# A change to a kernel

A Trainium2 kernel in Tile. Each change is traced through the code before it is run; then its result is given, and at the end why.

## The inputs

From the reference program:

~~~python
D_MODEL = 1024
BATCH = 1
SEQ = 512
DEPTH = 1
CHUNK = 64
Q_BLOCK = 128
ROPE_THETA = 500000.0
EPS = 1e-6
NEG = -1e30
MLA_HEADS = 8
MLA_Q_LORA = 384
MLA_KV_LORA = 256
MLA_NOPE = 64
MLA_ROPE = 32
MLA_V = 64
DSA_HEADS = 8
DSA_HEAD_DIM = 64
DSA_ROT = DSA_HEAD_DIM // 4
IDX_HEADS = 8
IDX_DIM = 64
IDX_ROT = IDX_DIM // 4
DSA_TOPK_MAX = 256
N_GROUPS = 8
EXPERTS_PER_GROUP = 4
N_EXPERTS = N_GROUPS * EXPERTS_PER_GROUP
EXPERT_FF = 256
TOPK_IN_GROUP = 2
IN_SIZES = (
    MLA_Q_LORA,
    MLA_KV_LORA,
    MLA_ROPE,
    DSA_HEADS * DSA_HEAD_DIM,
    DSA_HEADS * DSA_HEAD_DIM,
    DSA_HEADS * DSA_HEAD_DIM,
    IDX_HEADS * IDX_DIM,
    IDX_DIM,
    IDX_HEADS,
    D_MODEL,
    D_MODEL,
)
IN_WIDTH = sum(IN_SIZES)
DEPTH_2 = 2
HEAD_DIM = 128
ROT_DIM = HEAD_DIM // 4
DIL_PAIRS = ((128, 1), (512, 4), (2048, 16))
N_GROUPS_2 = len(DIL_PAIRS)
A_HEADS = D_MODEL // HEAD_DIM
A_WIDTH = A_HEADS * HEAD_DIM
A_QKV = N_GROUPS_2 * A_WIDTH
B_KEY = 128
B_VAL = 128
def setup_inputs(seed=0):
    out = dict(first_inputs(seed))
    for name, value in second_inputs(seed + 1).items():
        if name != "x":
            out[name + "_2"] = value
    return out
def setup_inputs(seed=0):
    import zlib
    import numpy as np
    out = dict(_drawn_inputs(seed))
    spreads = {}
    factors = {'mla_q_norm_g': 3.529,
     'mla_kv_norm_g': 2.89,
     'b_router_group': 4.009,
     'b_router_expert': 4.466,
     'q_gain_a_2': 8.0,
     'k_gain_a_2': 8.0,
     'mem_norm_gain_2': 8.0,
     'mem_q_gain_2': 8.0,
     'mem_k_gain_2': 8.0,
     'o_gain_b_2': 8.0}
    for name, (base, spread) in spreads.items():
        noise = np.random.default_rng([zlib.crc32(name.encode()), seed]).standard_normal(out[name].shape)
        drawn = base * np.exp(spread * noise) if base else spread * noise
        out[name] = __import__('jax').numpy.asarray(drawn.astype(out[name].dtype))
    for name, factor in factors.items():
        out[name] = (out[name] * factor).astype(out[name].dtype)
    return out
~~~

## The kernel

This version passes the check below. Parts that the changes do not touch are left out, as marked.

~~~python
import itertools
import math
from contextlib import ExitStack
import numpy as np
import concourse.bass as bass
import concourse.tile as tile
from concourse import mybir
from concourse.bass import ds
F32 = mybir.dt.float32
F32R = mybir.dt.float32r
BF = mybir.dt.bfloat16
I32 = mybir.dt.int32
U8 = mybir.dt.uint8
AF = mybir.ActivationFunctionType
OP = mybir.AluOpType
# ... lines 16 to 22 left out
NS = 64
def _units_k(w, kk):
    K, N = w.shape
    return np.ascontiguousarray(w.reshape(K // (128 * kk), kk, 128, N).transpose(0, 2, 1, 3))
def _units_n(w):
    K, N = w.shape
# ... lines 29 to 31 left out
def _rope_tables(n, half):
    inv = (THETA ** (-np.arange(half, dtype=np.float64) * 2.0 / (2 * half))).astype(np.float32)
    ang = (np.arange(n, dtype=np.float32)[:, None] * inv[None, :]).astype(np.float32).astype(np.float64)
# ... lines 35 to 37 left out
def _constants():
    c = {}
    c["ident"] = np.eye(128, dtype=np.float32)
# ... lines 41 to 45 left out
    c["iota"] = np.broadcast_to(np.arange(128, dtype=np.float32), (128, 128)).copy()
# ... lines 47 to 54 left out
    rows = np.concatenate([cosk.T, cosk.T, -sink.T, sink.T], 0) * sc
    tb[:64, 0] = sc
    tb[64:, 0] = rows
    tb[:64, 1] = rows
# ... lines 59 to 70 left out
    inv = (THETA ** (-np.arange(0, 32, 2, dtype=np.float64) / 32)).astype(np.float32)
# ... lines 72 to 78 left out
def layout(I):
# ... lines 80 to 108 left out
    wr = np.concatenate([f("w_router_group")[0], f("w_router_expert")[0]], 1)
    L["w_r"] = _units_k(wr, 8)[0]
# ... lines 111 to 127 left out
    for hp in range(4):
        hs = slice(2 * hp, 2 * hp + 2)
# ... lines 130 to 149 left out
    pos = f("positions_2")[0]
    L["pos"] = np.concatenate([pos.reshape(4, 128).T, pos.reshape(128, 4)], 1)
# ... lines 152 to 159 left out
    L["rows"] = np.concatenate([f("final_norm_g"),
                                f("q_gain_a_2")[0][:, :32].reshape(-1), f("k_gain_a_2")[0][:, :32].reshape(-1)])
    L.update(_constants())
    return {n: np.ascontiguousarray(a) for n, a in L.items()}
V_MIX, V_QN, V_KVN, V_A, V_B, V_MA, V_MB = 0, 8, 11, 13, 21, 29, 37
V_QG, V_KG, V_OG, V_MQ, V_MK, V_L0, V_L1, V_FFN, V_FIN = 45, 48, 51, 52, 54, 56, 64, 72, 80
N_VEC = 88
# ... lines 167 to 173 stand in the diff
        ap, name = self.plan[i]
        pool, tag, n = self.lanes[name][:3]
        if tag == "h":
            raw = [pool.tile([128, 512], F32, name="hraw", tag=tag, bufs=16) for _ in range(2)]
            for k in range(2):
                self.nc.sync.dma_start(raw[k], ap[:, k, :])
        else:
            raw = pool.tile([128] + list(ap.shape[1:]), F32, name=name + "raw", tag=tag, bufs=n)
            self.nc.sync.dma_start(raw, ap)
        self.raw.append(raw)
    def _split(self, i):
        nc, raw = self.nc, self.raw[i]
        pool, _, _, tag, n, every = self.lanes[self.plan[i][1]]
        self.raw[i] = None
        if not tag:
            self.done.append([raw[k] if isinstance(raw, list) else raw[:, k, :] for k in range(2)])
            return
        hi = pool.tile(list(raw.shape), F32R, name=tag + "hi", tag=tag + "hi", bufs=n)
        lo = pool.tile(list(raw.shape), F32R, name=tag + "lo", tag=tag + "lo", bufs=n)
        nc.scalar.activation(hi, raw, AF.Copy)
        self.count[tag] = self.count.get(tag, 0) + 1
        eng = nc.gpsimd if every and self.count[tag] % every == 0 else nc.vector
        eng.tensor_tensor(lo, raw, hi.bitcast(F32), OP.subtract)
        self.done.append((hi, lo))
    def _held(self, tag, upto):
        n = 0
        for j in range(self.pos, upto):
            _, raw, _, part, _, _ = self.lanes[self.plan[j][1]]
            n += raw == tag and (not part or j >= len(self.done))
            n += bool(part) and tag in (part + "hi", part + "lo")
        return n
    def advance(self):
        moved = True
        while moved:
            moved = False
            i, d = len(self.raw), len(self.done)
            if i < min(self.pos + self.ahead, len(self.plan)) and self.plan[i][1] in self.lanes:
                _, raw, raws, _, _, _ = self.lanes[self.plan[i][1]]
# ... lines 212 to 218 stand in the diff
                    moved = True
    def get(self):
        i = self.pos
        self.advance()
        self.pos += 1
        r = self.done[i]
        self.done[i] = None
        return r
    def rows(self, n):
        out = []
        for _ in range(n):
# ... lines 230 to 236 stand in the diff
BESIDE = ((0, 1), (1, 1))
BESIDE_B = (2, 1)
BEST = {3: 9, 2: 12, 1: 15}
FIRST = "mmmmmmmmmmmmxxxxhhh"
SHARES = ((48, dict(m=12, x=4, h=3, p=5, q=5, w=3, t=4)), (160, dict(m=12, x=4, h=3, p=5, q=5, w=3)),
          (176, dict(m=12, x=4, h=3)), (192, dict(m=12, h=3)))
MR = 12
def _dealt():
    out, due = list(FIRST), {}
    for end, shares in SHARES:
        total = sum(shares.values())
        while len(out) < end:
            for k, n in shares.items():
                due[k] = due.get(k, 0.0) + n / total
            k = max(shares, key=lambda z: due[z])
            due[k] -= 1.0
            out.append({"w": "v"}.get(k, k))
    return out
def build(tc, A, out, dbg=None):
# ... lines 256 to 258 left out
    V, S, G, T = nc.vector, nc.scalar, nc.gpsimd, nc.tensor
    cst = ctx.enter_context(tc.tile_pool(name="cst", bufs=1))
    wp = ctx.enter_context(tc.tile_pool(name="wp", bufs=1))
    xp = ctx.enter_context(tc.tile_pool(name="xp", bufs=1))
    ps = ctx.enter_context(tc.tile_pool(name="ps", bufs=1, space=PSUM))
    dr = ctx.enter_context(tc.tile_pool(name="dr", bufs=1, space=bass.MemoryType.DRAM))
# ... lines 265 to 270 left out
    def otp():
        return ps.tile([128, 512], F32, name="oT", tag="oT", bufs=1)
    def tap(name, ap, i=None):
        if name in dbg:
            d = dbg[name] if i is None else dbg[name][i]
            nc.sync.dma_start(d, ap)
    def load(pool, name, shape, dtype=F32):
        t = pool.tile(shape, dtype, name="c_" + name)
        nc.sync.dma_start(t, A[name])
        return t
    ident = load(cst, "ident", [128, 128])
# ... lines 282 to 284 left out
    def vec(c, n=1):
        return vecs[:, c:c + n]
    def rsq(pool, ss, n, name="rs", eps=None, ring=""):
        m = ss.shape[1]
        t = pool.tile([128, 4], F32, name=name + "a", tag="rsqa" + ring, bufs=2)
        r = pool.tile([128, 4], F32, name=name, tag="rsq" + ring, bufs=3)
        if eps is None:
            V.tensor_scalar(t[:, :m], ss, 1.0 / n, EPS, OP.mult, OP.add)
        elif eps.shape[1] == 1:
            V.tensor_scalar(t[:, :m], ss, 1.0 / n, eps, OP.mult, OP.add)
        else:
            V.scalar_tensor_tensor(t[:, :m], ss, 1.0 / n, eps, op0=OP.mult, op1=OP.add)
        G.tensor_tensor(r[:, :m], t[:, :m], mhalf[:, :m], OP.pow)
        return r
    def mm3(p, a, b, start, stop):
        T.matmul(p, a[0], b[0], start=start, stop=False)
        T.matmul(p, a[0], b[1], start=False, stop=False)
        T.matmul(p, a[1], b[0], start=False, stop=stop)
    def split(pool, src, tag, bufs, scale=None):
        n = src.shape[1]
        hi = pool.tile([128, n], F32R, name=tag + "h", tag=tag, bufs=bufs)
        lo = pool.tile([128, n], F32R, name=tag + "l", tag=tag, bufs=bufs)
        if scale is None:
            S.activation(hi, src, AF.Copy)
            V.tensor_tensor(lo, src, hi.bitcast(F32), OP.subtract)
        else:
            S.activation(hi, src, AF.Copy, scale=scale)
            V.scalar_tensor_tensor(lo, src, scale, hi.bitcast(F32), op0=OP.mult, op1=OP.subtract)
        return hi, lo
    def row_scale(pool, xs, n=1024):
        ss = pool.tile([128, 8], F32, name="ss", tag="ss", bufs=2)
        for c, x in enumerate(xs):
            junk = pool.tile([128, 1280], F32, name="junk", tag="PT", bufs=2)
            S.activation(junk[:, :n], x, AF.Square, accum_out=ss[:, c:c + 1])
        return rsq(pool, ss[:, :len(xs)], n)
    def transposed(xs, gain, pool, tag, bufs, nk=8, banks=(), tps=None, more=None, before=None):
        w = 128 * len(xs)
        tps = tps or [bank() for bank in banks]
        for c, x in enumerate(xs):
            if before:
                before(c)
            for k, tp in enumerate(tps):
                T.transpose(tp[:, c * 128:c * 128 + 128], x[:, k * 128:k * 128 + 128], ident)
        res = []
        for k in range(nk):
            if k < len(tps):
                tp = tps[k]
            else:
                tp = (more or tpp)()
                for c, x in enumerate(xs):
                    T.transpose(tp[:, c * 128:c * 128 + 128], x[:, k * 128:k * 128 + 128], ident)
# ... lines 336 to 341 left out
        V.scalar_tensor_tensor(t, t, EPS, t, op0=OP.mult, op1=OP.mult)
        return t
    def norm_tiles(pool, r, combed):
        R = memp.tile([128, 4], F32, name="R", tag="R", bufs=1)
        V.tensor_copy(R, r[:, :4])
        RB = memp.tile([128, 512], F32, name="RB", tag="RB", bufs=1)
        p = tpp()
        for c in range(4):
            T.matmul(p[:, c * 128:c * 128 + 128], R[:, c:c + 1].to_broadcast([128, 128]), ident, start=True, stop=True)
        S.activation(RB, p, AF.Copy)
        nrm.update(R=R, RB=RB, E=eps_of(R, "E"))
        if combed:
            RC = memp.tile([128, 4], F32, name="RC", tag="RC", bufs=1)
            for c in range(4):
                jk = pool.tile([128, 128], F32, name="hjk", tag="hjk", bufs=1)
                V.tensor_tensor_reduce(jk, RB[:, c::4], ident, 1.0, 0.0, OP.mult, OP.add, RC[:, c:c + 1])
            nrm.update(RC=RC, EC=eps_of(RC, "EC"))
    def run(c):
        return slice(c * 128, c * 128 + 128)
    def comb(c):
        return slice(c, None, 4)
    def memory_steps(ws, mT, consume, banks):
        p = [bank() for bank in banks]
        for u in range(4):
            w = ws.rows(1)
            for k in range(2):
                for c in range(2):
                    kk = 2 * u + k
                    mm3(p[c], tuple(z[:, run(c)] for z in mT[kk]), w[k], kk == 0, kk == 7)
                    if kk < 7:
# ... lines 372 to 375 left out
    def natural_wide(ws, hT, N, consume, banks):
        w = ws.rows(4)
        pp = [bank() for bank in banks]
        for k in range(8):
            for c in range(4):
                mm3(pp[c][:, :N], tuple(z[:, run(c)] for z in hT[k]), w[k], k == 0, k == 7)
        for c in range(4):
            consume(c, pp[c][:, :N])
    def natural_steps(ws, hT, N, consume, nunits=4, toks=run, banks=None):
        w = ws.rows(nunits)
        nk = len(w)
        for c in range(hT[0][0].shape[1] // 128):
# ... lines 388 to 395 left out
    def natural(*args, **kw):
        for _ in natural_steps(*args, **kw):
            pass
    def columns_steps(ws, hT, n, consume, nk=8):
        for j in range(n):
            hi, lo = ws.get()
            p = acc()
            w = hT[0][0].shape[1]
# ... lines 404 to 409 left out
    def columns(*args, **kw):
        for _ in columns_steps(*args, **kw):
# ... lines 412 to 417 left out
    def pump(steps, n=None):
        if n != 0:
            for i, _ in enumerate(steps):
                if i + 1 == n:
                    return
    def xtile(name):
        return xp.tile([128, 1024], F32, name=name, tag="xn", bufs=4)
    def rows_plan(ap):
        return [ap[i] for i in range(ap.shape[0])]
    plan1 = []
    for n in ("w_cq", "w_ckv", "w_qi"):
        plan1 += rows_plan(A[n])
    plan1 += rows_plan(A["w_uq"])[:4] + [A["w_uk"][0]] + rows_plan(A["w_uv"])
    plan1 += rows_plan(A["w_uq"])[4:] + [A["w_uk"][1]]
    for n in ("w_qb", "w_kb", "w_vb"):
        plan1 += rows_plan(A[n])
# ... lines 434 to 466 left out
    ws = Stream(nc, [(ap, "w") for ap in plan1 + kv0] + moe_u + plan2, ahead=3)
# ... lines 468 to 473 left out
    def softmax_tile(pool, pieces, W, tag, bufs=3):
# ... lines 475 to 481 left out
        S.activation(pt, pt, AF.Exp, bias=st[:, 0:1], scale=-1.0, accum_out=st[:, 2:3])
# ... lines 483 to 485 left out
    def swap_rope(pool, dst, src, tab, nh, half, eng, tag):
        a = pool.tile([128, nh, 2 * half], F32, name="ra", tag=tag + "a", bufs=1)
        b = pool.tile([128, nh, 2 * half], F32, name="rb", tag=tag + "b", bufs=1)
        bc = lambda ap: ap[:, None, :].to_broadcast([128, nh, ap.shape[1]])
# ... lines 490 to 493 left out
    def outproj(yT, xs, view, after=None):
# ... lines 495 to 497 left out
        for n in range(2):
            pp = [acc(), acc(), scp(), scp()]
            for u in range(nk // 2):
                hi, lo = ws.get()
                for c in range(4):
                    for k in range(2):
                        kk = 2 * u + k
# ... lines 505 to 575 left out
    def head_norm(pool, p, nh, tag, bufs, eps=None, ring=""):
# ... lines 577 to 585 left out
    memp = ctx.enter_context(tc.tile_pool(name="memp", bufs=1))
    hp_ = ctx.enter_context(tc.tile_pool(name="hp", bufs=1))
    c1 = ExitStack()
    ph = c1.enter_context(tc.tile_pool(name="ph1", bufs=1, reuse_waits="tile"))
    def chunk(tag, bufs, dtype=F32, pool=None, shape=None):
        return (pool or ph).tile(shape or [128, 512], dtype, name=tag, tag=tag, bufs=bufs)
# ... lines 592 to 596 left out
        ws.ahead = ahead
        ws.advance()
    ws.ahead = 8
# ... lines 600 to 603 left out
    R, RB = nrm["R"], nrm["RB"]
# ... lines 605 to 652 left out
    def rope_heads(c, p, nh, scale, tag, bufs, dup=False):
# ... lines 654 to 663 left out
    natural(ws, hT, 320, use_ckv, banks=(scp, otp, acc, acc))
# ... lines 665 to 677 left out
        for pr in range(4):
# ... lines 679 to 725 left out
    done = set()
    def bests(at, anchor):
        for i in (3, 2, 1):
            if BEST[i] <= at and i not in done and mbs[i] is not None:
                done.add(i)
# ... lines 731 to 733 left out
    def use_uv(c, p):
        t = chunk("v", 4)
        S.activation(t, p, AF.Copy, scale=0.5)
        va_.append(t)
    def attention_steps(prs, lhs, rhs, masks, vt, otag, obufs, res, beside):
        tiles = [(pr, i) for pr in prs for i in range(4)]
        col = [0, 512, 896, 1152]
        pts, oT, PT = {}, {}, {}
        def scores(pr, i):
            W = 128 * (i + 1)
            pp = [scp(), scp()] if beside else [None, None]
            for s in range(2):
                pp[s] = pp[s] or scp()
                a, b = lhs(2 * pr + s), rhs(2 * pr + s)
                T.matmul(pp[s][:, :W], a[:, i * 128:i * 128 + 128], b[:, :W], start=True, stop=True)
                if not beside:
                    pts[pr, s, i] = softmax_tile(ph, [(pp[s][:, :W], masks(i, W), 0)], W, "1", 4)
                    yield
            if beside:
                for s in range(2):
                    pts[pr, s, i] = softmax_tile(ph, [(pp[s][:, :W], masks(i, W), 0)], W, "1", 4)
                    yield
        def turn(pr, s, i):
            if i == 0:
                PT[pr, s] = ph.tile([128, 1280], F32, name="PT", tag="PT", bufs=2)
            pt = pts.pop((pr, s, i))
            tp = tpp()
            for j in range(i + 1):
                T.transpose(tp[:, j * 128:j * 128 + 128], pt[:, j * 128:j * 128 + 128], ident)
            for j in range(i + 1):
                q0 = col[j] + (i - j) * 128
                nc.any.tensor_copy(PT[pr, s][:, q0:q0 + 128], tp[:, j * 128:j * 128 + 128])
        def values(pr):
            o = otp()
            for j in range(4):
                w = 512 - 128 * j
                for s in range(2):
                    T.matmul(o[64 * s:64 * s + 64, j * 128:512],
                             vt[j][:, (2 * pr + s) * 64:(2 * pr + s) * 64 + 64], PT[pr, s][:, col[j]:col[j] + w],
                             start=j == 0, stop=j == 3)
            res.append(split(ph, o, otag, obufs))
        for n in range(len(tiles) + 1):
            if n < len(tiles):
                yield from scores(*tiles[n])
            if n:
                pr, i = tiles[n - 1]
                if i == 0 and n > 1:
                    values(pr - 1)
                    yield
                for s in range(2):
                    turn(pr, s, i)
# ... lines 785 to 791 left out
    def half_steps(hh):
        yield from columns_steps(ws, cqT, 4, lambda j, p: use_uq(4 * hh + j, p), nk=3)
        uk = ws.rows(1)
        for pr in (2 * hh, 2 * hh + 1):
            p = acc()
            for k in range(2):
                z0 = (pr % 2) * 128
# ... lines 799 to 801 left out
            for h in (2 * pr, 2 * pr + 1):
                t = chunk("k", 5)
                a, b = (slice(0, 64), slice(64, 128)) if h % 2 == 0 else (slice(64, 128), slice(0, 64))
                nc.any.tensor_copy(t[a], p[a])
                G.tensor_copy(t[b], kpeT[b])
# ... lines 807 to 809 left out
    pump(half_steps(0))
    natural(ws, ckvT, 512, use_uv, nunits=1)
# ... lines 812 to 814 left out
    with tc.manual_schedule(engines={mybir.EngineType.PE}):
        for n, _ in enumerate(att):
            pump(index, INDEX[n % 2])
            pump(fill, BESIDE[n >= 36][n % 2])
            bests(n // 4, last["softmax"])
        pump(fill)
    bests(99, last["softmax"])
    qbT = heads_T(qbn, "q", 5)
    kbT = roped_block(R, "k", 5)
    vb_, Rv = [], scaled(0.5)
    def use_vb(c, p):
        t = chunk("v", 4)
        S.activation(t, p, AF.Copy, scale=Rv[:, c:c + 1])
# ... lines 828 to 831 left out
    def part_a():
        for j in range(8):
            hi, lo = ws.get()
# ... lines 835 to 839 left out
            th = chunk("P1", 4)
            V.tensor_tensor(th, p, RB, OP.mult)
            S.activation(th, th, AF.Tanh, scale=0.5)
            yield
            hi, lo = ws.get()
# ... lines 845 to 852 left out
            V.scalar_tensor_tensor(t, th, 1.0, p, op0=OP.add, op1=OP.mult)
# ... lines 854 to 858 left out
    with tc.manual_schedule(engines={mybir.EngineType.PE}):
        for n, _ in enumerate(att):
            pump(fill, BESIDE_B[n % 2])
        pump(fill)
    def use_gb(j, p):
        t = chunk("o", 8)
        V.tensor_tensor(t, p, RB, OP.mult)
        S.activation(t, t, AF.Tanh, scale=0.5)
# ... lines 867 to 869 left out
    for j in range(8):
        hi, lo = ws.get()
# ... lines 872 to 874 left out
        V.scalar_tensor_tensor(sgb[j], sgb[j], 1.0, p, op0=OP.add, op1=OP.mult)
# ... lines 876 to 880 left out
    mo = c2.enter_context(tc.tile_pool(name="mo", bufs=1, reuse_waits="tile"))
    ws.lane("m", mo, "mraw", MR)
    ws.lane("h", hp_, "h", 3)
    ws.lane("t", mo, "mT", 4)
    ws.ahead = 45
    def bcast_row(pool, off, n, name, tag=None, bufs=1):
        t = pool.tile([128, n], F32, name=name, tag=tag or name, bufs=bufs)
        r = A["rows"]
        nc.sync.dma_start(t, bass.AP(tensor=r.tensor, offset=r.offset + off, ap=[[0, 128], [1, n]]))
        return t
    def hchunk(name, dtype=F32, shape=None):
        return hp_.tile(shape or [128, 512], dtype, name=name, tag="h", bufs=16)
    def big(name, tag, bufs):
        return mo.tile([128, 1024], F32, name=name, tag=tag, bufs=bufs)
    def kv_tiles():
        return (memp.tile([128, 1024], F32, name="kmT", tag="km", bufs=1),
                memp.tile([128, 1024], F32, name="vm", tag="vm", bufs=1))
    mT = mem_prep(mo)
    x1 = [xtile("x1") for _ in range(4)]
    xgs = [big("xg%d" % j, "xg%d" % j, 1) for j in range(2)]
# ... lines 901 to 912 stand in the diff
    nc.sync.dma_start(iota, A["iota"])
    trif = mo.tile([128, 512], F32, name="trif", tag="mkn", bufs=2)[:, :128]
    nc.sync.dma_start(trif, A["tri"])
    tri = mo.tile([128, 128], BF, name="tri")
# ... lines 917 to 922 stand in the diff
        return after
    x1v = x1d.rearrange("(c p) d -> c p d", p=128)
    sqh = square_half(mo, lambda: mo.tile([128, 512], F32, name="sqj", tag="mkn", bufs=2))
    x1T = []
    def x1_transpose(k):
        tp = tpp()
        for cc in range(4):
            T.transpose(tp[:, cc * 128:cc * 128 + 128], x1[cc][:, k * 128:k * 128 + 128], ident)
        if k >= 4:
            t = hchunk("x1T")
        elif k % 2 == 0:
            x1T2.append(memp.tile([128, 1024], F32, name="x1T", tag=("km", "vm")[len(x1T2)], bufs=1))
# ... lines 935 to 941 left out
        x1T.append(t)
# ... lines 943 to 950 left out
    outproj(yT, x1, xv, after_x1)
    if dbg.get("stop") == 1:
        for c in range(4):
            tap("x1", x1[c], c)
        c2.close()
        ctx.close()
        return
# ... lines 958 to 970 stand in the diff
    x1_transpose(5)
    pump(kv, ROUTER[0])
    x1_transpose(6)
    pump(kv, ROUTER[1])
# ... lines 975 to 999 stand in the diff
    gl, el = L[:, :, 0:8], L[:, :, 8:40]
    def first_max(src, n, name):
        m = small([4], name + "m")
        V.tensor_reduce(m, src, AX.X, OP.max)
        e = small([4, n], name + "e")
        V.tensor_tensor(e, src, bc(m[:, :, None], [4, n]), OP.is_equal)
        rev = bc(revi[:, None, :n] if n == 8 else revi[:, None, 4:8], [4, n])
        V.tensor_tensor(e, e, rev, OP.mult)
        f = small([4], name + "f")
# ... lines 1009 to 1025 stand in the diff
    ing = small([4, 4], "ing")
    V.tensor_reduce(ing, pe.rearrange("p c g e -> p c e g"), AX.X, OP.add)
    m1, o1 = first_max(ing, 4, "t")
# ... lines 1029 to 1039 stand in the diff
            T.matmul(ppos[:, i * 32:i * 32 + 32], tri if j == i else ones, both[:, j, :], start=j == 0, stop=j == i)
    for j in range(4):
        T.matmul(ppos[:, 128:160], ones, both[:, j, :], start=j == 0, stop=j == 3)
    pump(kv, ROUTER[5])
    t432 = small([4, 32], "t432")
    pos = []
    for z in range(2):
# ... lines 1047 to 1054 stand in the diff
        for v in range(2 * NS, 512, NS):
            V.tensor_scalar(b, src, v - 0.5, None, OP.is_ge)
            V.tensor_tensor(a, a, b, OP.add)
        return a
    zero8 = small([16], "zero8")
    V.memset(zero8, 0.0)
    def counts():
        n32 = steps(cntm, 32, "nx")
        nx = small([16], "nxp")
        V.tensor_reduce(nx, n32.rearrange("p (g e) -> p g e", e=2), AX.X, OP.max)
# ... lines 1065 to 1068 left out
        V.tensor_tensor(ofs, ofs, nx, OP.subtract)
        return nx, ofs, next_i
    def top_weights():
        ex = small([4, 8], "ex")
        V.tensor_tensor(ex, gl, bc(gm[:, :, None], [4, 8]), OP.subtract)
        S.activation(ex, ex, AF.Exp)
        wgp = small([4], "wgp")
        V.tensor_reduce(wgp, ex, AX.X, OP.add)
        V.reciprocal(wgp, wgp)
        e2 = small([4], "e2")
        V.tensor_tensor(e2, m2, m1, OP.subtract)
        S.activation(e2, e2, AF.Exp)
        rs = small([4], "rs2")
        V.tensor_scalar(rs, e2, 2.0, 2.0, OP.mult, OP.add)
        V.reciprocal(rs, rs)
# ... lines 1084 to 1103 stand in the diff
            pr = pos[z]
            if shift is not None:
# ... lines 1106 to 1113 stand in the diff
        p = otp()
        for h in range(2):
            for z in range(2):
                for i in range(4):
                    T.matmul(p[h * NS:h * NS + NS, :16 * n], R[z][:, i, :],
                             pay[z][:, i].rearrange("p (g e) n -> p e g n", e=2)[:, h],
                             start=z + i == 0, stop=z == 1 and i == 3)
        t = small([16, n], name, tag="slott%d" % n)
        V.tensor_copy(t, p[:, :16 * n].rearrange("p (g n) -> p g n", g=16))
        return t
    def slot_rows(t, n, name):
        f = small([n], name + "f")
        V.scalar_tensor_tensor(f, t[:, :, 0], 128.0, t[:, :, 1], op0=OP.mult, op1=OP.add)
        ix, ox = small([n], name + "i", I32), small([n], name + "o", I32)
        e = small([n], name + "e")
        V.tensor_scalar(e, f, 1.0, 4096.0, OP.is_lt, OP.mult)
        V.scalar_tensor_tensor(f, f, -128.0, e, op0=OP.add, op1=OP.add)
        V.tensor_copy(ox, f)
        V.tensor_scalar(e, f, 511.5, -512.0, OP.is_ge, OP.mult)
        V.tensor_tensor(ix, f, e, OP.add)
# ... lines 1134 to 1155 stand in the diff
            for k in range(4):
                T.transpose(tp[:, k * 128:k * 128 + 128], xg[:, (4 * q + k) * 128:(4 * q + k) * 128 + 128], ident)
            t = hchunk("xgt")
            V.tensor_tensor(t.rearrange("p (k n) -> p k n", k=4), tp.rearrange("p (k n) -> p k n", k=4),
                            vec(V_FFN + 4 * q, 4)[:, :, None].to_broadcast([128, 4, 128]), OP.mult)
            res += [t[:, k * 128:k * 128 + 128] for k in range(4)]
        return res
    sides = [slice(NS * e, NS * e + NS) for e in range(2)]
    def gate_up(get, X, p, us):
        for u in us:
            w = [get(), get()]
# ... lines 1167 to 1175 stand in the diff
    def turned(th):
        tp = tpp()
        for k in range(2):
            T.transpose(tp[:, k * 128:k * 128 + 128], th[:, k * 128:k * 128 + 128], ident)
        t = hchunk("hid")[:, :256]
        S.activation(t, tp[:, :256], AF.Copy)
        return t
    def down(get, t, ox):
        y = big("y", "y", 2)
        for n in range(2):
            w = [get(), get()]
            p = scp()
            for k in range(2):
                for e, z in enumerate(sides):
                    T.matmul(p[z], t[:, k * 128 + NS * e:k * 128 + NS * e + NS], w[e][k], start=k == 0, stop=k == 1)
            if n:
                V.tensor_copy(y[:, 512:], p)
            else:
                S.activation(y[:, :512], p, AF.Copy)
        nc.gpsimd.indirect_dma_start(out=yd, out_offset=bass.IndirectOffsetOnAxis(ap=ox, axis=0),
# ... lines 1196 to 1222 stand in the diff
        if j < 15:
            Xg = Xnext or Xg
            pg = acc() if j >= 0 else pg
            gate_up(ws.get, Xg, pg, range(3))
        if j < 14:
            Xnext = tokens(j + 2)
        if j >= 0:
            t = turned(th)
        if j < 15:
            gate_up(ws.get, Xg, pg, range(3, 4))
        if j >= 0:
            down(ws.get, t, odx[:, j:j + 1])
        if j == 0:
            pump(kv)
        if j == 14 and not dbg.get("noif"):
            nv = nc.values_load(next_i[0:1, 0:1], min_val=0, max_val=14)
    order.close()
    x2 = [xtile("x2") for _ in range(4)]
    for c in range(4):
        nc.sync.dma_start(x2[c], x1v[c])
    def extra(e):
# ... lines 1244 to 1250 left out
        V.tensor_tensor(u8, t8, iota[:, :16], OP.mult)
        V.tensor_reduce(gf[:, 0:1], u8, AX.X, OP.add)
        V.tensor_tensor(u8, t8, ofs, OP.mult)
        V.tensor_reduce(gf[:, 1:2], u8, AX.X, OP.add)
        gi = small([1], "xi", I32)
        V.tensor_copy(gi, gf[:, 0:1])
        sh = small([1], "xs")
        V.tensor_scalar(sh, gf[:, 1:2], -float(NS), float(NS * (e + 1)), OP.mult, OP.add)
        R = slot_ranks(sh[:, 0:1], "x")
        def of_pair(pay, n, name):
            t = slot_table(R, pay, n, name)
            V.tensor_tensor(t, t, t8[:, :, None].to_broadcast([128, 16, n]), OP.mult)
# ... lines 1263 to 1272 stand in the diff
            nc.sync.dma_start(raw, A["w_moe"][ds(gr, 1), u[0]].rearrange("a p (k n) -> p (a k) n", k=2))
            u[0] += 1
# ... lines 1275 to 1281 stand in the diff
            more.enter_context(tc.If(nv > e))
            extra(e)
        more.close()
    gF = bcast_row(mo, 0, 1024, "gF", "mraw", MR)
    a12, r12 = small([2, 4], "a12"), small([2, 4], "r12")
    s3, s4 = small([4], "s3"), small([4], "s4")
    ws.ahead = 8
    ms = []
    ET = mybir.EngineType
    with tc.manual_schedule(engines={ET.PE, ET.Activation, ET.DVE, ET.Pool}):
        kmB = [mo.tile([128, 512], F32, name="kmB", tag="mraw", bufs=MR) for _ in range(2)]
        ms, ms2 = ([big("m", "mraw", MR) for c in range(4)] for _ in range(2))
# ... lines 1294 to 1296 left out
        pump(vB_steps)
        kv = mem_k(1, mT, mo, lambda j: kmB[j])
        tps = [bank() for bank in (scp, scp, scp, otp, tpp, tpp)]
        def add_experts(c):
            pump(kv, AFTER[c])
# ... lines 1302 to 1304 left out
            S.activation(ms[c], x2[c], AF.Square, accum_out=s3[:, c:c + 1])
        hT = transposed(x2, gFA, hp_, "h", 16, tps=tps, more=scp, before=add_experts)
        for c in range(4):
            m = ms[c]
            (G if c < 1 else V).tensor_tensor(m, x2[c], gF, OP.mult)
            S.activation(m, m, AF.Square, accum_out=s4[:, c:c + 1])
        V.tensor_scalar(a12[:, 1], s3, 1.0 / 1024, EPS, OP.mult, OP.add)
        V.tensor_scalar(a12[:, 0], s4, 1.0 / 1024, None, OP.mult)
        V.scalar_tensor_tensor(a12[:, 0], a12[:, 1], EPS, a12[:, 0], op0=OP.mult, op1=OP.add)
        G.tensor_tensor(r12, a12, mhalf.rearrange("p (a c) -> p a c", a=2), OP.pow)
        pump(kv, AFTER[4])
    norm_tiles(mo, r12[:, 0], True)
    pump(kv)
# ... lines 1318 to 1323 left out
    if dbg.get("stop") == 2:
# ... lines 1325 to 1329 left out
    pa = c3.enter_context(tc.tile_pool(name="pa", bufs=1, reuse_waits="tile"))
    ATT = 128 ** -0.5
    posi = pa.tile([128, 8], I32, name="posi")
    nc.sync.dma_start(posi, A["pos"])
# ... lines 1334 to 1340 left out
    V.tensor_tensor(ang, bc(posf[:, :, None], [8, 16]), bc(invf[:, None, :], [8, 16]), OP.mult)
# ... lines 1342 to 1351 left out
    for shift, add in ((0.25, math.pi / 2), (0.0, 0.0)):
        kk, rr = tmp[:, 1], tmp[:, 2 + len(sc_)]
        V.tensor_scalar(kk, ang, 1 / two_pi, shift, OP.mult, OP.add)
        V.tensor_scalar(kk, kk, magic, None, OP.add)
        V.tensor_scalar(kk, kk, -magic, None, OP.add)
        cur = ang
        for v in parts:
            V.scalar_tensor_tensor(rr, kk, -v, cur, op0=OP.mult, op1=OP.add)
# ... lines 1360 to 1365 left out
    nc.sync.dma_start(grow[:, :192], bass.AP(tensor=A["rows"].tensor, offset=A["rows"].offset + 1024, ap=[[0, 128], [1, 192]]))
    rtab = pa.tile([128, 4, 3, 2, 2, 32], F32, name="rtab")
    for qk in range(2):
        s0 = -ATT if qk == 0 else 1.0
        for g in range(3):
            gr = grow[:, (3 * qk + g) * 32:(3 * qk + g) * 32 + 32]
            g1, g2 = gr[:, 0:16], gr[:, 16:32]
            cz = slice(0, 4) if g == 0 else slice(4, 8)
            for lo, gg in ((0, g1), (16, g2)):
                V.scalar_tensor_tensor(rtab[:, :, g, qk, 0, lo:lo + 16], cosA[:, cz], s0,
                                       bc(gg[:, None, :], [4, 16]), op0=OP.mult, op1=OP.mult)
            for lo, gg, s in ((0, g2, -s0), (16, g1, s0)):
                V.scalar_tensor_tensor(rtab[:, :, g, qk, 1, lo:lo + 16], sinA[:, cz], s,
                                       bc(gg[:, None, :], [4, 16]), op0=OP.mult, op1=OP.mult)
    gv = pa.tile([128, 6], F32, name="gv")
    V.tensor_scalar(gv[:, 0:3], vec(V_QG, 3), -ATT, None, OP.mult)
    V.tensor_copy(gv[:, 3:6], vec(V_KG, 3))
    V.memset(gv[0:32, :], 1.0)
    maska = pa.tile([128, 4, 512], BF, name="maska")
    for c in range(4):
        mt = pa.tile([128, 512], F32, name="mt", tag="nat", bufs=5)
        nc.sync.dma_start(mt, A["maska"][:, c, :])
        G.tensor_copy(maska[:, c, :], mt)
    def qk_block(g):
        nat = []
        def use(c, p):
# ... lines 1392 to 1396 left out
            w = lambda ap, n: ap[:, :, None, :].to_broadcast([128, 2, 2, n])
            G.tensor_tensor(a, v[:, :, :, 0:32], w(tb[:, :, 0, :], 32), OP.mult)
            G.tensor_tensor(b[:, :, :, 0:16], v[:, :, :, 16:32], w(tb[:, :, 1, 0:16], 16), OP.mult)
            G.tensor_tensor(b[:, :, :, 16:32], v[:, :, :, 0:16], w(tb[:, :, 1, 16:32], 16), OP.mult)
            G.tensor_tensor(v[:, :, :, 0:32], a, b, OP.add)
            nat.append(t)
        natural(ws, hT, 512, use, toks=comb if g else run)
        res = []
        for j in range(4):
            tp = tpp()
            for c in range(4):
                T.transpose(tp[:, c * 128:c * 128 + 128], nat[c][:, j * 128:j * 128 + 128], ident)
            t = pa.tile([128, 512], F32, name="qk", tag="qk", bufs=12)
            S.activation(t, tp, AF.Copy, scale=gv[:, 3 * (j // 2) + g:3 * (j // 2) + g + 1])
            res.append(t)
        return res
    def v_block(pool, tag, bufs, toks=run, banks=None):
        res = []
        def use(c, p):
            t = pool.tile([128, 512], F32, name="v", tag=tag, bufs=bufs)
            nc.any.tensor_scalar(t, p, nrm["RC" if toks is comb else "R"][:, c:c + 1], None, OP.mult)
            res.append(t)
        natural(ws, hT, 512, use, toks=toks, banks=banks)
        return res
    def gate_block(pool, p, onpool):
        g, th = (pool.tile([128, 512], F32, name="gt", tag="gt", bufs=3) for _ in range(2))
        if onpool:
            S.activation(g, p, AF.Copy)
            G.tensor_tensor(g, g, nrm["RB"], OP.mult)
        else:
            V.tensor_tensor(g, p, nrm["RB"], OP.mult)
        S.activation(th, g, AF.Tanh, scale=0.5)
        V.scalar_tensor_tensor(g, th, 1.0, g, op0=OP.add, op1=OP.mult)
        return g
    def gates(pool, n):
        res = []
        columns(ws, hT, n, lambda j, p: res.append(gate_block(pool, p, pool is not pa)))
# ... lines 1434 to 1447 left out
    def attend_A(h, qk, v):
        s = h % 2
        vs = slice((h % 4) * 128, (h % 4) * 128 + 128)
        oT = otp()
        PT0 = pa.tile([128, 2, 512], F32, name="PT0", tag="PT0", bufs=2)
        q0, k0 = qk[0][s], qk[0][2 + s]
        for c in range(4):
            cs = slice(c * 128, c * 128 + 128)
# ... lines 1456 to 1462 left out
            pt = softmax_tile(pa, [(p, maska[:, c, :], 0)], 512, "A")
            tp = tpp()
            for j in range(4):
                T.transpose(tp[:, j * 128:j * 128 + 128], pt[:, j * 128:j * 128 + 128], ident)
            nc.any.tensor_copy(PT0[:, :, cs], tp[:, :256].rearrange("p (x a) -> p x a", x=2))
            PT = pa.tile([128, 256], F32, name="PT", tag="PT12", bufs=2)
# ... lines 1469 to 1477 left out
    def gated(pool, oT, g2, scale=0.5, combed=False):
# ... lines 1479 to 1483 left out
        V.scalar_tensor_tensor(d, a, scale, b, op0=OP.mult, op1=OP.mult)
# ... lines 1485 to 1490 left out
    def mem_attend(pool, l, kv, y, qbufs, pbufs, nat=None):
# ... lines 1492 to 1504 left out
        for h in range(4):
            oT = otp()
            for c2_ in range(2):
# ... lines 1508 to 1516 left out
                for c in range(2):
                    S.activation(pt[:, c, :], p3[:, c, :], AF.Exp, bias=st[:, c:c + 1], scale=-1.0,
                                 accum_out=st[:, 2 + c:3 + c])
# ... lines 1520 to 1527 left out
                PT = pool.tile([128, 2, 512], F32R, name="PTm", tag="PT0", bufs=2)
# ... lines 1529 to 1556 left out
    ss = pa.tile([128, 8], F32, name="ss5")
# ... lines 1558 to 1571 left out
    pb = c4.enter_context(tc.tile_pool(name="pb", bufs=1, reuse_waits="tile"))
# ... lines 1573 to 1628 left out
        at = atf[h % 2]
# ... lines 1630 to 1671 left out
        q, k, tot, at = gla[h]["q"], gla[h]["k"], gla[h]["tot"], atf[h % 2]
# ... lines 1673 to 1697 left out
        on = head_norm(pb, o, 4, "nat", 2, nrm["E"])
        for _ in range(3):
# ... lines 1700 to 1718 left out
    with tc.manual_schedule(engines={mybir.EngineType.PE}):
# ... lines 1720 to 1734 left out
        for _ in tail:
# ... lines 1736 to 1750 left out
    arrays, A = {}, {}
    for name, a in layout(inputs).items():
        arrays["in_" + name] = a
        A[name] = nc.dram_tensor("in_" + name, a.shape, mybir.dt.from_np(a.dtype), kind="ExternalInput").ap()
# ... lines 1755 to 1759 left out
~~~

## The check

Each version is built for the chip and then run in the instruction-level simulator with its race detector on. The run must end, and the outputs must be finite and agree with the reference within bounds. A version can fail by a data race, a semaphore race, a deadlock, NaN or inf, wrong values, a read of memory that it has not written, or a refusal by the build. The simulator fills memory that was never written with NaN and refuses most reads of bytes that still belong to an earlier tile. Tile gives a tile its slot at its first write; tiles of one tag take their slots in the order in which the code first writes them, while other ready work may be reordered; a deadlock over slots is found when the kernel is built. The race detector takes semaphore waits and drains, with what follows from them, as order. Queue order serves between TensorE's matmuls and transposes, except in the row-tile case below; on another engine it does not order a compute instruction's write after an earlier compute instruction's read, whatever the distance. It also counts as data races, when nothing orders them, two engines on one PSUM bank and 32-partition quadrant, reads included; two matmuls from different row tiles of one tiling mode into one bank and quadrant; and two Pool instructions in which different Q7 cores both read or both write the same 16 partitions, the cores being counted from each operand's start partition. A wait on an engine's compute instruction covers its earlier compute instructions. Most reads of SBUF or PSUM bytes last written under another tensor's name are refused, padding included.

## Change 1, to the kernel above

~~~diff
--- before.py
+++ after.py
@@ -167,7 +167,7 @@
 class Stream:
     def __init__(self, nc, plan, ahead):
         self.nc, self.plan, self.ahead = nc, plan, ahead
-        self.lanes, self.count, self.raw, self.done, self.pos = {}, {}, [], [], 0
+        self.lanes, self.count, self.raw, self.done, self.pos, self.upto = {}, {}, [], [], 0, None
     def lane(self, name, pool, raw, raws, part=None, parts=0, pool_every=0):
         self.lanes[name] = (pool, raw, raws, part, parts, pool_every)
     def _load(self, i):
@@ -212,7 +212,7 @@
                 if self._held(raw, i) < raws:
                     self._load(i)
                     moved = True
-            if not moved and d < i:
+            if not moved and d < i and (self.upto is None or d < self.upto):
                 _, _, _, part, parts, _ = self.lanes[self.plan[d][1]]
                 if not part or max(self._held(part + "hi", d), self._held(part + "lo", d)) < parts:
                     self._split(d)
@@ -230,7 +230,7 @@
             hi, lo = self.get()
             out += [(hi[:, k, :], lo[:, k, :]) for k in range(hi.shape[1])]
         return out
-ROUTER = (1, 1, 1, 2, 4, 4, 8)
+ROUTER = (1, 1, 1, 2, 8, 6)
 AFTER = (5, 3, 3, 3, 1)
 FILL = (4, 4, 4, 3, 3, 3, 3)
 INDEX = (1, 0)
@@ -901,12 +901,9 @@
     for t in xgs:
         G.memset(t, 0.0)
     ss = mo.tile([128, 8], F32, name="ss2")
-    wr = big("wr", "y", 2)[:, :512].rearrange("p (k n) -> p k n", k=8)
-    G.memset(wr, 0.0)
-    nc.sync.dma_start(wr[:, :, :40], A["w_r"])
-    V.tensor_tensor(wr, wr, vec(V_FFN, 8)[:, :, None].to_broadcast([128, 8, 64]), OP.mult)
-    ident2 = mo.tile([128, 40], F32, name="ident2")
-    V.tensor_tensor(ident2, ident[:, :40], ident[:, 64:104], OP.add)
+    wr = big("wr", "y", 2)[:, :320].rearrange("p (k n) -> p k n", k=8)
+    nc.sync.dma_start(wr, A["w_r"])
+    V.tensor_tensor(wr, wr, vec(V_FFN, 8)[:, :, None].to_broadcast([128, 8, 40]), OP.mult)
     br = mo.tile([128, 40], F32, name="br")
     nc.sync.dma_start(br, bass.AP(tensor=A["b_r"].tensor, offset=A["b_r"].offset, ap=[[0, 128], [1, 40]]))
     iota = mo.tile([128, 128], F32, name="iota")
@@ -917,6 +914,21 @@
     G.tensor_copy(tri, trif)
     ones = mo.tile([128, 128], BF, name="ones")
     G.memset(ones, 1.0)
+    def small(shape, name, dtype=F32, tag=None, rows=128):
+        return mo.tile([rows] + shape, dtype, name=name, tag=tag or name)
+    def bc(ap, shape):
+        return ap.to_broadcast([128] + shape)
+    basei = [small([4, 5], "basei%d" % z, BF) for z in range(2)]
+    for z in range(2):
+        for i in range(4):
+            V.memset(basei[z][:, i, 0:1], float(4 * z + i + 1))
+    iop = small([1], "iop")
+    junkp = mo.tile([128, 512], F32, name="junkp", tag="mkn", bufs=2)[:, :128]
+    V.scalar_tensor_tensor(junkp, ident, 1.0, iota, op0=OP.mult, op1=OP.mult, accum_out=iop)
+    for z in range(2):
+        V.tensor_copy(basei[z][:, :, 1], iop.to_broadcast([128, 4]))
+    revi = small([8], "revi")
+    V.tensor_scalar(revi, iota[:, :8], -1.0, 8.0, OP.mult, OP.add)
     def square_half(pool, junk):
         def after(c, n, t):
             S.activation(junk(), t, AF.Square, accum_out=ss[:, 2 * c + n:2 * c + n + 1])
@@ -958,13 +970,20 @@
     kvA = kv_tiles()
     half_of = lambda t: lambda j: t[:, 512 * j:512 * j + 512]
     kv = itertools.chain(mem_v(mT, half_of(kvA[1]), (scp, scp)), mem_k(0, mT, mo, half_of(kvA[0]), (scp, scp)))
+    def half_sums(pool):
+        s4 = pool.tile([128, 4], F32, name="ss4_", tag="ss4_")
+        s2 = ss.rearrange("p (c n) -> p c n", n=2)
+        V.tensor_tensor(s4, s2[:, :, 0], s2[:, :, 1], OP.add)
+        return s4
     order = ExitStack()
-    order.enter_context(tc.manual_schedule(engines={mybir.EngineType.PE}))
-    plT = otp()
+    order.enter_context(tc.manual_schedule(engines={mybir.EngineType.PE, mybir.EngineType.DVE}))
+    pl = otp()
     def logits(k):
         for kk in (k, k + 1):
-            q = slice(64 * (kk % 2), 64 * (kk % 2) + 64)
-            T.matmul(plT[q], wr[:, kk, :], x1T[kk], start=kk < 2, stop=kk > 5)
+            for c in range(4):
+                T.matmul(pl[:, c * 40:c * 40 + 40], x1T[kk][:, run(c)], wr[:, kk, :], start=kk + c == 0,
+                         stop=kk == 7 and c == 3)
+    ws.upto = len(plan1) + 5
     logits(0)
     logits(2)
     x1_transpose(4)
@@ -975,25 +994,19 @@
     x1_transpose(7)
     logits(4)
     pump(kv, ROUTER[2])
+    r = rsq(mo, half_sums(mo), 1024)
     logits(6)
-    lT = mo.tile([128, 512], F32, name="lT", tag="mkn", bufs=2)
-    V.tensor_copy(lT, plT)
+    def three(dst, src, n):
+        for z in range(3):
+            V.tensor_copy(dst[:, :, n * z:n * z + n], src)
+            if z < 2:
+                V.tensor_tensor(src, src, dst[:, :, n * z:n * z + n], OP.subtract)
+    r1 = small([4, 1], "r1")
+    V.tensor_copy(r1[:, :, 0], r[:, :4])
+    three(basei[0][:, :, 2:5], r1, 1)
+    V.tensor_copy(basei[1][:, :, 2:5], basei[0][:, :, 2:5])
     pump(kv, ROUTER[3])
-    pl = otp()
-    for c in range(4):
-        T.matmul(pl[:, c * 40:c * 40 + 40], lT[:, c * 128:c * 128 + 128], ident2, start=True, stop=True)
-    pump(kv, ROUTER[4])
-    def half_sums(pool):
-        s4 = pool.tile([128, 4], F32, name="ss4_", tag="ss4_")
-        s2 = ss.rearrange("p (c n) -> p c n", n=2)
-        V.tensor_tensor(s4, s2[:, :, 0], s2[:, :, 1], OP.add)
-        return s4
-    r = rsq(mo, half_sums(mo), 1024)
     ws.lane("x", xp, "xn", 4)
-    def small(shape, name, dtype=F32, tag=None, rows=128):
-        return mo.tile([rows] + shape, dtype, name=name, tag=tag or name)
-    def bc(ap, shape):
-        return ap.to_broadcast([128] + shape)
     L = small([4, 40], "lg")
     V.tensor_tensor(L, pl[:, :160].rearrange("p (c n) -> p c n", c=4), bc(r[:, :4, None], [4, 40]), OP.mult)
     V.tensor_tensor(L, L, bc(br[:, None, :], [4, 40]), OP.add)
@@ -1009,17 +1022,6 @@
         V.tensor_reduce(f, e, AX.X, OP.max)
         V.tensor_tensor(e, rev, bc(f[:, :, None], [4, n]), OP.is_equal)
         return m, e
-    basei = [small([4, 5], "basei%d" % z, BF) for z in range(2)]
-    for z in range(2):
-        for i in range(4):
-            V.memset(basei[z][:, i, 0:1], float(4 * z + i + 1))
-    iop = small([1], "iop")
-    junkp = mo.tile([128, 512], F32, name="junkp", tag="mkn", bufs=2)[:, :128]
-    V.scalar_tensor_tensor(junkp, ident, 1.0, iota, op0=OP.mult, op1=OP.mult, accum_out=iop)
-    for z in range(2):
-        V.tensor_copy(basei[z][:, :, 1], iop.to_broadcast([128, 4]))
-    revi = small([8], "revi")
-    V.tensor_scalar(revi, iota[:, :8], -1.0, 8.0, OP.mult, OP.add)
     gm, oh = first_max(gl, 8, "g")
     pe = small([4, 8, 4], "pe")
     V.tensor_tensor(pe, el.rearrange("p c (g e) -> p c g e", e=4), bc(oh[:, :, :, None], [4, 8, 4]), OP.mult)
@@ -1029,11 +1031,18 @@
     V.scalar_tensor_tensor(ing, o1, -HUGE, ing, op0=OP.mult, op1=OP.add)
     m2, o2 = first_max(ing, 4, "u")
     sel = [small([4, 8, 4], "sel%d" % z, BF) for z in range(2)]
+    flat = [z.rearrange("p c g e -> p c (g e)") for z in sel]
+    def payload(base, z, n, name):
+        p = small([4, 32, n], name, BF)
+        G.tensor_tensor(p, bc(base[:, :, None, :], [4, 32, n]), bc(flat[z][:, :, :, None], [4, 32, n]), OP.mult)
+        return p
+    payi = []
     for z, o in enumerate((o1, o2)):
         V.tensor_tensor(sel[z], bc(oh[:, :, :, None], [4, 8, 4]), bc(o[:, :, None, :], [4, 8, 4]), OP.mult)
+        payi.append(payload(basei[z], z, 5, "payi%d" % z))
     both = small([4, 32], "both", BF)
-    flat = [z.rearrange("p c g e -> p c (g e)") for z in sel]
     V.tensor_tensor(both, flat[0], flat[1], OP.add)
+    pump(kv, ROUTER[4])
     ppos = otp()
     for i in range(4):
         for j in range(i + 1):
@@ -1047,8 +1056,6 @@
         V.tensor_tensor(t432, flat[z], ppos[:, :128].rearrange("p (c n) -> p c n", c=4), OP.mult)
         pos.append(small([4], "pos%d" % z))
         V.tensor_reduce(pos[z], t432, AX.X, OP.add)
-    cntm = small([32], "cntm")
-    V.tensor_scalar(cntm, ppos[:, 128:160], -1.0, None, OP.add)
     def steps(src, n, name):
         a, b = small([n], name + "a"), small([n], name + "b")
         V.tensor_scalar(a, src, NS - 0.5, None, OP.is_ge)
@@ -1084,20 +1091,6 @@
         V.tensor_tensor(wgp, wgp, rs, OP.mult)
         V.tensor_tensor(e2, e2, wgp, OP.mult)
         return wgp, e2
-    def three(dst, src, n):
-        for z in range(3):
-            V.tensor_copy(dst[:, :, n * z:n * z + n], src)
-            if z < 2:
-                V.tensor_tensor(src, src, dst[:, :, n * z:n * z + n], OP.subtract)
-    def payload(base, z, n, name):
-        p = small([4, 32, n], name, BF)
-        V.tensor_tensor(p, bc(base[:, :, None, :], [4, 32, n]), bc(flat[z][:, :, :, None], [4, 32, n]), OP.mult)
-        return p
-    r1 = small([4, 1], "r1")
-    V.tensor_copy(r1[:, :, 0], r[:, :4])
-    three(basei[0][:, :, 2:5], r1, 1)
-    V.tensor_copy(basei[1][:, :, 2:5], basei[0][:, :, 2:5])
-    payi = [payload(basei[z], z, 5, "payi%d" % z) for z in range(2)]
     def slot_ranks(shift, name):
         res = []
         for z in range(2):
@@ -1106,8 +1099,7 @@
                 pr = small([4], name + "r")
                 V.tensor_scalar(pr, pos[z], shift, None, OP.subtract)
             R = small([4, NS], name + "R", BF, "slotR%d" % z)
-            for i in range(4):
-                V.tensor_scalar(R[:, i, :], iota[:, :NS], pr[:, i:i + 1], None, OP.is_equal)
+            V.tensor_tensor(R, bc(iota[:, None, :NS], [4, NS]), bc(pr[:, :, None], [4, NS]), OP.is_equal)
             res.append(R)
         return res
     def slot_table(R, pay, n, name):
@@ -1134,22 +1126,26 @@
         w = small([n], name + "w")
         V.tensor_tensor(w, t[:, :, 4], t[:, :, 3], OP.add)
         V.tensor_tensor(w, w, t[:, :, 2], OP.add)
+        V.tensor_scalar(w, w, 0.5, None, OP.mult)
         return ix, ox, w
-    def slot_weights(t, n, name):
+    def slot_weights(t, hr, n, name):
         w = small([n], name)
         V.tensor_tensor(w, t[:, :, 2], t[:, :, 1], OP.add)
         V.tensor_tensor(w, w, t[:, :, 0], OP.add)
+        for _ in range(2):
+            V.scalar_tensor_tensor(w, hr, 2.0, w, op0=OP.mult, op1=OP.mult)
         return w
     ranks = slot_ranks(None, "s0")
+    cntm = small([32], "cntm")
+    V.tensor_scalar(cntm, ppos[:, 128:160], -1.0, None, OP.add)
     idx, odx, rw = slot_rows(slot_table(ranks, payi, 5, "ti"), 16, "v0")
-    pump(kv, ROUTER[6])
     order.close()
-    def gather_tokens(j, ix, rms):
+    ws.upto = None
+    def gather_tokens(j, ix):
         xg = xgs[j % 2]
         nc.gpsimd.indirect_dma_start(out=xg, out_offset=None, in_=x1d,
                                      in_offset=bass.IndirectOffsetOnAxis(ap=ix, axis=0),
                                      bounds_check=511, oob_is_err=False)
-        V.tensor_scalar(xg, xg, rms, None, OP.mult)
         res = []
         for q in range(2):
             tp = tpp()
@@ -1167,9 +1163,9 @@
             for k in range(2):
                 for e, z in enumerate(sides):
                     T.matmul(p[z], X[2 * u + k][:, z], w[e][k], start=u + k == 0, stop=u + k == 4)
-    def hidden(p, w):
+    def hidden(p, hr, w):
         th = hchunk("th")[:, :256]
-        S.activation(th, p[:, :256], AF.Tanh, scale=0.5)
+        S.activation(th, p[:, :256], AF.Tanh, scale=hr)
         V.scalar_tensor_tensor(th, th, 1.0, p[:, :256], op0=OP.add, op1=OP.mult)
         V.scalar_tensor_tensor(th, th, w, p[:, 256:], op0=OP.mult, op1=OP.mult)
         return th
@@ -1196,27 +1192,27 @@
                                      in_=y, in_offset=None, bounds_check=1023, oob_is_err=False)
     gFA = small([8], "gFA")
     V.tensor_tensor(gFA, vec(V_FIN, 8), vec(V_A, 8), OP.mult)
-    Xg = gather_tokens(0, idx[:, 0:1], rw[:, 0:1])
+    Xg = gather_tokens(0, idx[:, 0:1])
     pump(kv, 32 - sum(ROUTER))
     basew = [small([4, 3], "basew%d" % z, BF) for z in range(2)]
     payw = []
     for z, w in enumerate(top_weights()):
         three(basew[z], w[:, :, None], 1)
         payw.append(payload(basew[z], z, 3, "payw%d" % z))
-    cw = slot_weights(slot_table(ranks, payw, 3, "tw"), 16, "cw")
+    cw = slot_weights(slot_table(ranks, payw, 3, "tw"), rw, 16, "cw")
     nx, ofs, next_i = counts()
     def store_v(c, p):
         t = mo.tile([128, 512], F32, name="vm", tag="mkn", bufs=2)
         S.activation(t, p, AF.Copy)
         nc.sync.dma_start(kvd[:, 1024 + 512 * c:1536 + 512 * c], t)
     def tokens(j):
-        return gather_tokens(j, idx[:, j:j + 1], rw[:, j:j + 1])
+        return gather_tokens(j, idx[:, j:j + 1])
     order = ExitStack()
     order.enter_context(tc.manual_schedule(engines={mybir.EngineType.PE}))
     pg, Xnext = acc(), None
     for j in range(-1, 16):
         if j >= 0:
-            th = hidden(pg, cw[:, j:j + 1])
+            th = hidden(pg, rw[:, j:j + 1], cw[:, j:j + 1])
         if j == 8:
             mT = mem_load(mo)
             vB_steps = memory_steps(ws, mT, store_v, (scp, otp))
@@ -1263,10 +1259,10 @@
             u = small([1, n], name + "u", tag="xu%d" % n)
             V.tensor_reduce(u[:, 0, :], t.rearrange("p g n -> p n g"), AX.X, OP.add)
             return u
-        ix, ox, rms = slot_rows(of_pair(payi, 5, "xit"), 1, "ey")
-        w = slot_weights(of_pair(payw, 3, "xwt"), 1, "eyw")
+        ix, ox, hr = slot_rows(of_pair(payi, 5, "xit"), 1, "ey")
+        w = slot_weights(of_pair(payw, 3, "xwt"), hr, 1, "eyc")
         gr = nc.values_load(gi[0:1, 0:1], engines=[mybir.EngineType.SP], min_val=0, max_val=15)
-        X = gather_tokens(e, ix, rms)
+        X = gather_tokens(e, ix)
         u = [0]
         def get():
             raw = mo.tile([128, 2, 512], F32, name="mraw", tag="mraw", bufs=MR)
@@ -1275,7 +1271,7 @@
             return [raw[:, k, :] for k in range(2)]
         p = acc()
         gate_up(get, X, p, range(4))
-        down(get, turned(hidden(p, w[:, 0:1])), ox)
+        down(get, turned(hidden(p, hr[:, 0:1], w[:, 0:1])), ox)
     if not dbg.get("noif"):
         more = ExitStack()
         for e in range(14):
~~~

### Trace

1. Hunks in order.
 - `Stream.upto`: a new cap, tested before `_split`.
 - `ROUTER`: seven entries become six, (1,1,1,2,8,6).
 - `wr`: the "y" tile, now read as [128,8,40]; the memset and `ident2` go.
 - `small`, `bc`, `basei`, `iop`, `junkp`, `revi` move up, before `square_half`.
 - `half_sums` moves up; DVE joins the manual schedule; logits accumulate straight into `pl` (one oT bank); `ws.upto = len(plan1) + 5`.
 - `rsq`, `three`, `r1` move before the logits end; `lT` goes.
 - `payload` goes to Pool and moves into the sel loop; the ROUTER[4] pump moves.
 - `cntm` moves after `ranks`.
 - `slot_ranks`: one broadcast compare.
 - `slot_rows` returns half of r; `slot_weights` multiplies by r twice; the token scaling in `gather_tokens` is gone; `hidden` takes `hr`; `extra` follows, with tag "eyc".

2. Does `wr` load whole? `L["w_r"] = _units_k(wr, 8)[0]` with w of 1024 by 40 gives [128,8,40]. The tile slice `[:, :320]` as (k n), k=8, is [128,8,40]. The DMA writes every byte that the multiply and `wr[:, kk, :]` read, so the removed memset leaves no gap.

3. Does the shared bank accumulate correctly? `start=kk + c == 0` holds only at kk=0, c=0. That matmul has M=128, so by the Trainium skill's PSUM page `first_mm` clears the bits of the whole 2 KiB bank on four quadrants and sets columns 0..39. kk=0, c=1 writes 40..79 with bits clear: overwrite. c=2 and c=3 do the same for 80..159. At kk=1 all 160 columns have bits set: add. At kk=7 likewise, with stop at c=3. No second start falls in this bank until `ppos`. The columns are disjoint in the free dimension, as the skill's first idiom asks. Output row is the token in block c, column c*40+n, which is how `pl[:, :160].rearrange` reads it.

4. Is `pl` kept alone? oT has one buffer. Between `logits(0)` and the read into `L`, the printed code uses tpp for x1 transposes and scp for the kv steps. `ppos = otp()` comes after `L` is written. Closed by that order.

5. Do the km/vm slots collide? x1T for k<4 lives in tags km and vm, and `kvA` takes the same tags at its first write. All of `logits(0)` and `logits(2)` come before the first pump, and mem_v consumes only at its kk=7, so old readers are earlier in program order.

6. Can the cap starve `get`? Pumps inside the region sum to 1+1+1+2+8+6 = 19. `pump(kv, 32 - sum(ROUTER))` brings the count to 32 steps, 16 for each memory projection (the yield lines 372 to 375 are left out). At that get, i = len(plan1)+4 < upto, so `done[i]` is made. Unit 5 is fetched only after `ws.upto = None`. This assumes plan1 is consumed by then; what lies between is not all printed, but nothing shown fetches out of turn.

7. Does the cap block loads? It guards only `_split`. Loading tests `_held` from `pos`. m-lane items have no part and count until consumed either way, limited by 12. No slot is awaited that the split alone would free, except raw w slots for the last three kv units, and they free after the cap lifts. Closed.

8. Can in-order DVE deadlock with in-order PE? A cycle needs a write whose slot is freed by an instruction later in the program. Split tiles: `advance` runs inside `get` after the previous unit's matmuls were issued, and `_held` counts from `pos`. mkn (2 buffers) holds, among others, trif, junkp and sqj; the first two have their last access before the first sqj. r lives in "rsq" with 3 buffers. The small tiles have one buffer for each tag; is any tag live twice? `slot_rows(…, "ey")` makes tag "eyw", live through `hidden`; the weight now has "eyc", so no clash. "v0w" and "cw" also differ.

9. Moved reads: `iota` is loaded before `junkp`; `basei` columns 0 and 1 are written early, 2:5 by `three` and by the copy, all before `payload`. `revi` precedes `first_max`. `flat` is defined before `payload`. `ss` comes from ACT's accum_out in `after_x1`, ahead of `half_sums`. ROUTER[5] is still used; ROUTER[6] has no user left.

10. Is `payload` legal on Pool? Operands are SBUF bf16 with patterns [128,4,32,5], three free dims, no PSUM. All operands start at partition 0, so each Q7 core keeps its own 16 partitions. Products are by 0 or 1, hence exact.

11. `cntm` reads `ppos[:, 128:160]` after the ranks but before `slot_table` takes oT. The same tile is still alive, so this read is good, and `counts()` is called later.

12. `slot_ranks`: iota [128,1,64] and pr [128,4,1] both broadcast to [128,4,64], matching R. Values up to 63 are exact in comparison; output is 0 or 1.

13. Is the algebra right? Before, g = rG and u = rU, result (tanh(g/2)+1)·g·u·w. Now p holds G and U; scale=hr = r/2 gives tanh(rG/2); result (…+1)·G·U·w'. `slot_weights` does w = (hr·2)·w twice, i.e. w·r². Equal. The scale operand `rw[:, j:j+1]` is [128,1] by slot, and p's rows are `sides` slots, 64·e + s, the same order as `slot_table`.

14. Empty slots: hr=0, w'=0, and `ix` is out of bounds so xg keeps old rows. Could those be NaN? xgs are memset to 0, later rows hold finite x1. tanh(0)=0, times finite, times 0 gives 0. The output row is 3968 and is dropped by `bounds_check=1023`.

15. xg is now read by the transposes straight after the indirect DMA; both touch the tile, so Tile orders them, and the following gather into the same tile waits for them as well. In `extra`, hr is [128,1] and w is small([1]); shapes agree.

16. Weighing: no fault is found. The riskiest new access is the one-start accumulation of four column blocks in `pl`; `start=kk + c == 0` being the first matmul issued in that bank closes it. Next is the split cap, where 19 steps fit five units under 16 steps per projection. The forecast is a pass, with the remaining doubt in unseen step counts and the DVE ordering.

Verdict before the run: it passes the check (chance of passing: 83 in 100).

### Result

The version passed the check.

## Why change 1 passed

A near version deadlocked:

~~~text
DeadlockException: Deadlock detected!
Tile eyw_6194 (needed by I-6195, InstTensorTensor from kernel.py::1133) is waiting for a slot of tag 'eyw' (without tag= or offset=, a tile's tag is its name) of pool 'mo' (bufs=1); all of that tag's slots are held by eyw_6168.
If the tiles on a line above must be live at the same time, raise bufs= for their tag or give some of them another tag.
  line 1752, in kernel: with tile.TileContext(nc, schedule_with_timeline_sim=True) as tc:
~~~

From that version to this one:

~~~diff
--- before.py
+++ after.py
@@ -1261,5 +1261,5 @@
             return u
         ix, ox, hr = slot_rows(of_pair(payi, 5, "xit"), 1, "ey")
-        w = slot_weights(of_pair(payw, 3, "xwt"), hr, 1, "eyw")
+        w = slot_weights(of_pair(payw, 3, "xwt"), hr, 1, "eyc")
         gr = nc.values_load(gi[0:1, 0:1], engines=[mybir.EngineType.SP], min_val=0, max_val=15)
         X = gather_tokens(e, ix)
~~~

The place where it could most easily have broken is `extra`. There `slot_rows(of_pair(payi, 5, "xit"), 1, "ey")` makes its weight tile with `w = small([n], name + "w")`, so its name and tag are "eyw". This change returns that tile as `hr`, already halved, and keeps it live: `slot_weights` reads it in `V.scalar_tensor_tensor(w, hr, 2.0, w, ...)`, and `hidden(p, hr[:, 0:1], w[:, 0:1])` reads it later still.

`small` gives `tag=tag or name`, and the pool "mo" was opened with `bufs=1`. With "eyw" as its last argument, `slot_weights` asks for the same one-slot tag. Its first write is the add of `t[:, :, 2]` and `t[:, :, 1]`, ahead of the reads of `hr`. The slot cannot be released until those reads are done, and the two in `slot_weights` need the new tile. The message says this: tile eyw_6194, needed by an InstTensorTensor, waits while eyw_6168 holds all slots.

The line `w = slot_weights(of_pair(payw, 3, "xwt"), hr, 1, "eyc")` gives the second tile its own slot. The rule, one slot per tag at bufs=1, comes from the message and the `small` code. In the main path the names "v0w" and "cw" already differ.

On a chip. No chip run of this version is shown, and a pass in the simulator leaves that open.

The trace in hindsight. Step 8 decided it: `tag "eyw", live through hidden; the weight now has "eyc", so no clash`, exactly the near version's fault. The last step nevertheless ranked the `pl` accumulation and the split cap as riskiest and left this name out.

Step 1 is wrong on one point: only `rsq` moves before the logits end, while `three` and `r1` come after `logits(6)`. Recounted: 1+1+1+2+8+6 = 19, and 32 − 19 = 13 steps are left for `pump(kv, 32 - sum(ROUTER))`.

Step 6 rests partly on left-out yield lines and on plan1 being consumed by then, which it says; step 4 leaves the tiles behind `scp()` and `tpp()`, and the bodies of `mem_v` and `mem_k`, to left-out lines without saying so. The pass settles, for the build and simulator, the split cap, the in-order DVE and the single start in `pl`.

To carry over. When a change keeps a helper's returned tile live longer, work out the tags the helper builds from its name argument and check that no later tile takes the same tag in a bufs=1 pool before the last read.
